# Attention value product reworked: half-block cuts of the band, a second PSUM accumulator, and a hand-managed buffer for transposed probabilities

A Trainium2 kernel in Tile, reviewed for correctness before it was run.

## The reference

~~~python
import math
import jax, jax.numpy as jnp
from jax import lax
import numpy as np
D_MODEL = 1024
BATCH = 1
SEQ = 4096
DEPTH = 1
D_MIX = D_MODEL
D_ATTN = D_MIX // 2
D_POOL = D_MIX - D_ATTN
HEAD_DIM = 64
N_Q_HEADS = D_ATTN // HEAD_DIM
N_KV_HEADS = 2
Q_PER_KV = N_Q_HEADS // N_KV_HEADS
D_KV = N_KV_HEADS * HEAD_DIM
WINDOW = 128
BLOCK = 128
N_BUCKETS = 32
MAX_DISTANCE = 128
POOL_WINDOWS = (2, 4, 8, 16)
N_POOL_GROUPS = len(POOL_WINDOWS)
POOL_GROUP = D_POOL // N_POOL_GROUPS
D_IN = 2 * D_ATTN + 2 * D_KV + 2 * D_POOL
EPS = 1e-6
NEG = -1e30
kernel_name = "hymba_bidir_swa_pool_hybrid"
def rmsnorm(x, g):
    xf = x.astype(jnp.float32)
    y = xf * lax.rsqrt(jnp.mean(xf * xf, axis=-1, keepdims=True) + EPS)
    return (y * g.astype(jnp.float32)).astype(x.dtype)
def t5_bucket(rel):
    nb = N_BUCKETS // 2
    max_exact = nb // 2
    ret = jnp.where(rel > 0, nb, 0)
    n = jnp.abs(rel)
    nf = jnp.maximum(n, 1).astype(jnp.float32)
    large = max_exact + (jnp.log(nf / max_exact) / math.log(MAX_DISTANCE / max_exact)
                         * (nb - max_exact)).astype(jnp.int32)
    large = jnp.minimum(large, nb - 1)
    return ret + jnp.where(n < max_exact, n, large)
def banded_attention(q, k, v, rel_bias, sink):
    B, S = q.shape[0], q.shape[1]
    nb = S // BLOCK
    qb = q.reshape(B, nb, BLOCK, N_KV_HEADS, Q_PER_KV, HEAD_DIM)
    pad = ((0, 0), (BLOCK, BLOCK), (0, 0), (0, 0))
    kp = jnp.pad(k, pad).reshape(B, nb + 2, BLOCK, N_KV_HEADS, HEAD_DIM)
    vp = jnp.pad(v, pad).reshape(B, nb + 2, BLOCK, N_KV_HEADS, HEAD_DIM)
    kw = jnp.concatenate([kp[:, :-2], kp[:, 1:-1], kp[:, 2:]], axis=2)
    vw = jnp.concatenate([vp[:, :-2], vp[:, 1:-1], vp[:, 2:]], axis=2)
    scale = HEAD_DIM ** -0.5
    s = jnp.einsum('bnqkgd,bnskd->bnkgqs', qb, kw).astype(jnp.float32) * scale
    qi = jnp.arange(BLOCK)[:, None]
    kj = jnp.arange(3 * BLOCK)[None, :]
    rel = (kj - BLOCK) - qi
    bias = rel_bias.astype(jnp.float32)[t5_bucket(rel)]
    bias = jnp.transpose(bias, (2, 0, 1)).reshape(N_KV_HEADS, Q_PER_KV, BLOCK, 3 * BLOCK)
    key_pos = jnp.arange(nb)[:, None] * BLOCK - BLOCK + jnp.arange(3 * BLOCK)[None, :]
    valid = (jnp.abs(rel) <= WINDOW)[None] & ((key_pos >= 0) & (key_pos < S))[:, None, :]
    s = jnp.where(valid[None, :, None, None], s + bias[None, None], NEG)
    sk = sink.astype(jnp.float32).reshape(1, 1, N_KV_HEADS, Q_PER_KV, 1, 1)
    m = jnp.maximum(jnp.max(s, axis=-1, keepdims=True), sk)
    p = jnp.exp(s - m)
    p = p / (jnp.sum(p, axis=-1, keepdims=True) + jnp.exp(sk - m))
    o = jnp.einsum('bnkgqs,bnskd->bnqkgd', p.astype(v.dtype), vw)
    return o.reshape(B, S, N_Q_HEADS * HEAD_DIM)
def multiscale_pool(u, pool_w, pool_scale):
    B, S, _ = u.shape
    uf = u.astype(jnp.float32)
    c = jnp.concatenate([jnp.zeros((B, 1, D_POOL), jnp.float32), jnp.cumsum(uf, axis=1)], axis=1)
    t = jnp.arange(S)
    outs = []
    for gi, w in enumerate(POOL_WINDOWS):
        left = w // 2
        right = w - 1 - left
        lo = jnp.maximum(t - left, 0)
        hi = jnp.minimum(t + right + 1, S)
        sl = slice(gi * POOL_GROUP, (gi + 1) * POOL_GROUP)
        cg = c[..., sl]
        mean = (cg[:, hi] - cg[:, lo]) / (hi - lo).astype(jnp.float32)[None, :, None]
        outs.append(mean - uf[..., sl])
    y = jnp.stack(outs, axis=2)
    y = jnp.einsum('bsgc,gcd->bsgd', y, pool_w.astype(jnp.float32)).reshape(B, S, D_POOL)
    return (y * pool_scale.astype(jnp.float32)).astype(u.dtype)
def setup_inputs(seed: int = 0) -> dict:
    key = jax.random.key(seed)
    ks = jax.random.split(key, 10)
    f32 = jnp.float32
    x = jax.random.normal(ks[0], (BATCH, SEQ, D_MODEL), f32)
    pre_norm_g = 1.0 + 0.05 * jax.random.normal(ks[1], (DEPTH, D_MODEL), f32)
    w_in = jax.random.normal(ks[2], (DEPTH, D_MODEL, D_IN), f32) * D_MODEL ** -0.5
    rel_bias = 0.5 * jax.random.normal(ks[3], (N_BUCKETS, N_Q_HEADS), f32)
    attn_sink = 0.5 * jax.random.normal(ks[4], (DEPTH, N_Q_HEADS), f32)
    pool_w = jax.random.normal(ks[5], (DEPTH, N_POOL_GROUPS, POOL_GROUP, POOL_GROUP), f32) * POOL_GROUP ** -0.5
    pool_scale = 1.0 + 0.1 * jax.random.normal(ks[6], (DEPTH, D_POOL), f32)
    w_out = jax.random.normal(ks[7], (DEPTH, D_MIX, D_MODEL), f32) * D_MIX ** -0.5
    post_norm_g = 1.0 + 0.05 * jax.random.normal(ks[8], (DEPTH, D_MODEL), f32)
    return {"x": x, "pre_norm_g": pre_norm_g, "w_in": w_in, "rel_bias": rel_bias,
            "attn_sink": attn_sink, "pool_w": pool_w, "pool_scale": pool_scale,
            "w_out": w_out, "post_norm_g": post_norm_g}
def reference(x, pre_norm_g, w_in, rel_bias, attn_sink, pool_w, pool_scale, w_out, post_norm_g):
    B, S, _ = x.shape
    splits = [D_ATTN, D_ATTN + D_KV, D_ATTN + 2 * D_KV,
              2 * D_ATTN + 2 * D_KV, 2 * D_ATTN + 2 * D_KV + D_POOL]
    for l in range(DEPTH):
        h = rmsnorm(x, pre_norm_g[l])
        proj = jnp.einsum('bsd,de->bse', h, w_in[l])
        q, k, v, g_a, u_p, g_p = jnp.split(proj, splits, axis=-1)
        q = q.reshape(B, S, N_Q_HEADS, HEAD_DIM)
        k = k.reshape(B, S, N_KV_HEADS, HEAD_DIM)
        v = v.reshape(B, S, N_KV_HEADS, HEAD_DIM)
        a = banded_attention(q, k, v, rel_bias, attn_sink[l]) * jax.nn.silu(g_a)
        p = multiscale_pool(u_p, pool_w[l], pool_scale[l]) * jax.nn.silu(g_p)
        mixed = jnp.einsum('bse,ed->bsd', jnp.concatenate([a, p], axis=-1), w_out[l])
        x = x + rmsnorm(mixed, post_norm_g[l])
    return x
_drawn_inputs = setup_inputs
def setup_inputs(seed=0):
    import zlib
    import numpy as np
    out = dict(_drawn_inputs(seed))
    spreads = {}
    factors = {'attn_sink': 8.0}
    for name, (base, spread) in spreads.items():
        noise = np.random.default_rng([zlib.crc32(name.encode()), seed]).standard_normal(out[name].shape)
        drawn = base * np.exp(spread * noise) if base else spread * noise
        out[name] = __import__('jax').numpy.asarray(drawn.astype(out[name].dtype))
    for name, factor in factors.items():
        out[name] = (out[name] * factor).astype(out[name].dtype)
    return out
~~~

## The kernel before

This version passed the check below.

Parts that the change does not touch are left out, as marked.

~~~python
from contextlib import ExitStack
import numpy as np
import concourse.bass as bass
import concourse.tile as tile
from concourse import mybir
from concourse._compat import with_exitstack
F32 = mybir.dt.float32
F16 = mybir.dt.float16
BF16 = mybir.dt.bfloat16
I32 = mybir.dt.int32
AF = mybir.ActivationFunctionType
ALU = mybir.AluOpType
PSUM = bass.MemoryType.PSUM
DRAM = bass.MemoryType.DRAM
P = 128
S = 4096
D = 1024
KT = D // P
T = 512
NM = S // T
NB = S // P
BPM = T // P
NH = 8
PT_BUFS = 3
PN_BUFS = 2
QR = 32
NK = 2 * P + QR
W_BUFS = 6
EPS = 1e-6
NEG = -1e30
NF = 4 * P
FR = 32
A_GP, A_GA, A_U = 0, 4, 8
B_K, B_V, B_Q = 0, 1, 2
SB = 12
O11, O12, O21, O22, OT1, OT2, OT4, OT3 = range(8)
HK = KT // 2
UT = 2 * P
NU = S // UT
H_SCALE = 2.0**9
HALF = 2 * P
X_SQ = 1.0 / (D**0.5 * H_SCALE)
W_SCALE = 2.0**14
QKV_EVAC = 2.0**-13
UP_EVAC = 2.0**-35
GA_SCALE = 2.0**-35
P_SCALE = 2.0**14
@with_exitstack
def hybrid_layer(ctx: ExitStack, tc, io, out):
    nc = tc.nc
    ctx.enter_context(nc.allow_low_precision("float16 pairs that carry a float32"))
    const = ctx.enter_context(tc.tile_pool(name="const", bufs=1))
    comm = ctx.enter_context(tc.tile_pool(name="comm", bufs=2))
    dram = ctx.enter_context(tc.tile_pool(name="dram", bufs=1, space=DRAM))
    gemm = ctx.enter_context(tc.tile_pool(name="gemm", bufs=1, space=PSUM))
    banks = [0]
    def bank(name):
        banks[0] += 1
        return gemm.tile([P, T], F32, name=name, tag=f"acc{banks[0] % 3}")
    g_pre = const.tile([P, KT], F32, name="g_pre")
    nc.sync.dma_start(g_pre, io["g_pre"])
    mhalf = const.tile([P, 1], F32, name="mhalf")
    nc.vector.memset(mhalf, -0.5)
    raw = const.tile([P, W_BUFS, D], F32, name="raw")
    ybig = const.tile([P, 4, D], F32, name="ybig")
    xt = const.tile([P, 3, 2, 2, HK, HALF], F16, name="xt")
    raw16 = raw.rearrange("p s d -> p (s d)").bitcast(F16)
    wb_h = raw16[:, : 6 * D].rearrange("p (j k c) -> p j k c", j=6, k=KT)
    wb_l = raw16[:, 6 * D :].rearrange("p (j k c) -> p j k c", j=6, k=KT)
# ... lines 70 to 74 left out
    sc = const.tile([P, 18], F32, name="sc")
    isc = const.tile([P, 18], F32, name="isc")
    cg = const.tile([P, 8], F32, name="cg")
    usc = const.tile([P, 4], F32, name="usc")
    cga = const.tile([P, 2], F32, name="cga")
    invc = const.tile([P, NH], F32, name="invc")
    negc = const.tile([P, NH], F32, name="negc")
    nsink = const.tile([P, NH], F32, name="nsink")
    rowsc = const.tile([P, KT], F32, name="rowsc")
    sigma = const.tile([P, 1], F32, name="sigma")
    epss = const.tile([P, 1], F32, name="epss")
    psc = const.tile([P, 4], F32, name="psc")
    f_row = dram.tile([NH, 512], F32, name="f_row")
    f_scr = dram.tile([NH, FR + 1, NF], F32, name="f_scr")
    x_scr = dram.tile([NU, P, 2, 2, HK, HALF], F16, name="x_scr")
    rs_scr = dram.tile([NM, T], F32, name="rs_scr")
    yp_scr = dram.tile([NB, P, 4, P], F32, name="yp_scr")
    ga_scr = dram.tile([NB, P, 4, P], F32, name="ga_scr")
    w_scr = dram.tile([8, P, 2, HK, 512], F16, name="w_scr")
    wb_scr = dram.tile([2, P, 2, D], F16, name="wb_scr")
    wq_scr = dram.tile([8, P, 2, 2, 512], F16, name="wq_scr")
    y_scr = dram.tile([NM, 2, P, 2, 2, HK, HALF], F16, name="y_scr")
    def scale_pow(dst, n2, floor, top, op=ALU.add):
        m2 = comm.tile([P, 1], F32, name="m2", tag="m2")
        nc.vector.tensor_reduce(out=m2, in_=n2, axis=mybir.AxisListType.X, op=op)
        m3 = comm.tile([P, 1], F32, name="m3", tag="m3")
# ... lines 101 to 103 left out
        m4 = comm.tile([P, 1], F32, name="m4", tag="m4")
# ... lines 105 to 117 left out
    with ExitStack() as actx:
        pa = actx.enter_context(tc.tile_pool(name="pa", bufs=2))
        pa1 = actx.enter_context(tc.tile_pool(name="pa1", bufs=1))
        psa = actx.enter_context(tc.tile_pool(name="psa", bufs=2, space=PSUM))
        ones16 = pa1.tile([P, P], BF16, name="ones16")
        nc.vector.memset(ones16, 1.0)
        ones32 = pa1.tile([P, P], F32, name="ones32")
        nc.vector.memset(ones32, 1.0)
        wa = pa1.tile([P, 3, 2, 7 * HK, HALF], F16, name="wa")
        cbig = pa1.tile([P, 8, T], F32, name="cbig")
        edge = pa1.tile([P, 4, 16], F32, name="edge")
        pw = pa1.tile([P, 4, P], F32, name="pw")
        wsq = pa1.tile([P, 18], F32, name="wsq")
        osq = pa1.tile([P, KT], F32, name="osq")
# ... lines 132 to 134 left out
        E = mybir.EngineType
# ... lines 136 to 140 left out
        def first_use():
            nc.scalar.activation(pa1.tile([P, 1], F32, name="dummya"), mhalf, AF.Silu)
        def x_load(b):
            nc.sync.dma_start(ybig[:, b], io["x"][b * P : (b + 1) * P, :])
        def x_square(b, eng=None, src=None):
            junk = pa.tile([P, D], BF16, name=f"jk{b}", tag="sq")
            m, i = divmod(b, BPM)
            if i == 0:
                rs_t[m] = pa.tile([P, 2, BPM], F32, name=f"ssq{m}", tag="ssq")
# ... lines 150 to 188 left out
        XB, WB, YB = (2, 1, 0), (0, 2, 1), (1, 0, 2)
# ... lines 190 to 195 left out
        PLACE = {
# ... lines 197 to 199 left out
        def x_nat(b):
            xn_t[b] = pa.tile([P, D], F32, name=f"xn{b}", tag="xn")
# ... lines 202 to 206 left out
        def rs_spread(m):
            rb_t[m] = pa1.tile([P, T], F32, name=f"rb{m}", tag="rb")
# ... lines 209 to 249 left out
        gg = pa.tile([P, KT, P], BF16, name="gg", tag="yt")
# ... lines 251 to 262 left out
        def raw_put(key):
# ... lines 264 to 268 left out
            if raw_wait:
                raw_load(*raw_wait.pop(0))
        def raw_load(key, src):
            if raw_free:
# ... lines 273 to 282 left out
        def w_fold(si):
            nc.vector.tensor_tensor(out=raw_k(si), in0=raw_k(si), in1=gb, op=ALU.mult)
        def w_fold_act(si, part):
            for k in range(4 * part, 4 * part + 4):
                nc.scalar.activation(
# ... lines 288 to 291 left out
        def u_prod(j, half):
            wt = raw_of(("u", j))
            pp = psa.tile([P, 4, P], F32, name=f"wup{j}_{half}", tag="wup", bufs=3)
# ... lines 295 to 308 left out
        def w_square_raw(si):
            t = pa.tile([P, 2, T], F32, name=f"sq{si}", tag="gp", bufs=3)
# ... lines 311 to 314 left out
        def w_norm_raw(si, of):
            first = of not in n2_t
            if first:
                n2_t[of] = psa.tile([P, 2, P], F32, name=f"n2_{of}", tag="n2")
# ... lines 319 to 324 left out
        def w_square(si):
            junk = pa.tile([P, D], BF16, name=f"wj{si}", tag="sq")
            nc.scalar.activation(junk, raw_of(si), AF.Square, accum_out=wsq[:, si : si + 1])
        def norm_prod(name, rhs):
            n2_t[name] = psa.tile([P, KT], F32, name=f"n2_{name}", tag="n2")[:, : rhs.shape[1]]
# ... lines 330 to 468 left out
        def row_load():
            row_t["b"] = pa1.tile([32, NH], F32, name="rbias")
            nc.sync.dma_start(row_t["b"], io["rel_bias"])
            row_t["o"] = pa.tile([32, 512], F32, name="onehot", tag="yt")
            nc.sync.dma_start(row_t["o"], io["onehot"])
        def row_prod():
            row_t["p"] = psa.tile([NH, 512], F32, name="fp", tag="wup", bufs=3)
            nc.tensor.matmul(row_t["p"], row_t["b"], row_t["o"], start=True, stop=True)
        def row_keep():
            row_t["s"] = pa.tile([NH, 512], F32, name="fs", tag="yt")
# ... lines 479 to 486 left out
        def small_loads():
            row_t["sk"] = pa1.tile([P, NH], F32, name="sk")
# ... lines 489 to 492 left out
            row_t["m"] = pa1.tile([P, 3 * P], F32, name="mask")
# ... lines 494 to 552 left out
        def out_square(k):
            junk = pa.tile([P, D], BF16, name=f"oj{k}", tag="sq")
# ... lines 555 to 618 left out
        def u_tile(m, n):
            if (m, n) not in u_t:
                u_t[m, n] = pa.tile([P, 2, T + 16], F32, name=f"u{m}_{n}", tag="u", bufs=3)
            return u_t[m, n]
        def g_tile(m, n):
            if (m, n) not in g_t:
                g_t[m, n] = pa.tile([P, 2, T], F32, name=f"gp{m}_{n}", tag="gp", bufs=3)
            return g_t[m, n]
        def ga_tile(*key):
            if key not in s_t:
                s_t[key] = pa.tile(
# ... lines 630 to 660 left out
        def pool_tile(m, j):
# ... lines 662 to 665 left out
            for lv in range(j + 1):
                n -= 1 << lv
                nxt = pa.tile([P, T + 16], F32, name=f"ws{m}_{j}_{lv}", tag="ws")
# ... lines 669 to 683 left out
            if m == NM - 1 and j > 1:
                t = pa.tile([P, D], F32, name=f"yt{m}_{j}", tag="xn")[:, :T]
            else:
                t = pa.tile([P, T], F32, name=f"yt{m}_{j}", tag="yt")
# ... lines 688 to 713 left out
        def warm_up():
            junk = psa.tile([P, 512], F32, name="warm", tag="wup", bufs=3)
            for n in range(6):
                nc.tensor.matmul(junk, ones16, gg[:, :4], start=(n == 0), stop=(n == 5))
        def weight(si, a, k, slot=None):
            g, r = divmod(si, 4)
            n, c = divmod(r, 2)
# ... lines 721 to 762 left out
        QU, QP, QG = 2, 0, 1
        STEPS = (
# ... lines 765 to 768 left out
        def product(m, op, q):
            name, slot, what = STEPS[op]
            if what == "p1":
                acc_t[m, q, "a"] = gemm.tile([P, 2, HALF], F32, name=f"ch{m}_{q}", tag=f"acc{q}")
            elif what == "c11":
                acc_t[m, q, "b"] = psa.tile(
                    [P, 2, HALF], F32, name=f"pb{m}_{q}", tag="wup", bufs=3
                )
            elif what == "c22":
                acc_t[m, q, "a"] = gemm.tile([P, 2, HALF], F32, name=f"cl{m}_{q}", tag=f"acc{q}")
# ... lines 779 to 797 left out
        def dest(m, q, n, h):
# ... lines 799 to 803 left out
            return ga_tile(m, n, h).rearrange("p (c t) -> p c t", c=2)
        def join(m, q, b, part, n, h):
            c = cbig[:, c_t[m, q, part]].rearrange("p (c t) -> p c t", c=2)
            nc.vector.tensor_tensor(
# ... lines 808 to 811 left out
        def silus(m, q, n, h, src):
            for i in range(2):
# ... lines 814 to 816 left out
                )
        def gates(m, q, part, n, h):
            silus(m, q, n, h, cbig[:, c_t[m, q, part]].rearrange("p (c t) -> p c t", c=2))
            c_free.append(c_t.pop((m, q, part)))
# ... lines 821 to 825 left out
        def plain_ga(m, n, h):
            ga_bank[n, h] = acc = (
                psa.tile([P, 2, HALF], F32, name=f"pg{n}{h}", tag="wup", bufs=3) if n
                else gemm.tile([P, 2, HALF], F32, name=f"pg{n}{h}", tag=f"acc{QG}")
# ... lines 830 to 882 left out
        SLOT = 5.2
        PT = 2.62
        OP = 3 * PT
        MACRO = 7 * OP
# ... lines 887 to 1097 left out
        def load_x_first(u):
            nc.sync.dma_start(xt[:, 1 + u], x_scr[u])
        def q_pair(c, m, d, sums, *parts):
            s1, s2 = Q1 + c, Q1 + c + 2
            at_(m, d - 9.0, w_load, s1, io["w_b"][B_Q + c])
# ... lines 1103 to 1173 left out
    pb = ctx.enter_context(tc.tile_pool(name="pb", bufs=2, reuse_waits="tile"))
    pb1 = ctx.enter_context(tc.tile_pool(name="pb1", bufs=1, reuse_waits="tile"))
    ps_s = ctx.enter_context(tc.tile_pool(name="ps_s", bufs=1, space=PSUM, reuse_waits="tile"))
    ps_o = ctx.enter_context(tc.tile_pool(name="ps_o", bufs=1, space=PSUM, reuse_waits="tile"))
    wo = {
        o: pb1.tile([P, 2, HK, 512], F16, name=f"wo{o}")
# ... lines 1180 to 1182 left out
    RK = 4 * UT
    k_all = pb1.tile([P, 2, RK], F16, name="k_all")
    wq_b = pb1.tile([P, 3, 2, 2, HK, P], F16, name="wq_b")
    p_all = pb1.tile([P, 4, 3 * P], F32, name="p_all")
    q_t, v_t = {}, {}
    def rb(b):
        return NB - 1 - b
    def ru(u):
        return NU - 1 - u
    def x_slot(m, name):
# ... lines 1193 to 1232 left out
    s_bank = [ps_s.tile([P, 2, 512], F32, name=f"s{i}") for i in range(2)]
    def scores(b, half):
        u, tl = b // 2, rb(b) % 2 * P
        kbs = keys(b)
        first = (rb(b) - 1 + kbs[0]) * P
        if 0 < b < NB - 2:
            parts = [(QR * r, QR, QR * r, QR * r + NK) for r in range(P // QR)]
        else:
            parts = [(0, P, 0, len(kbs) * P)]
        s_t[b, half] = s_bank
        for jj in range(2):
            for n, (qi, ki) in enumerate(((0, 0), (1, 0), (0, 1))):
                for r0, nr, lo, hi in parts:
                    k0 = (first + lo) % RK
                    cut = min(hi, lo + RK - k0)
                    for c0, c1, kc in ((lo, cut, k0), (cut, hi, 0)):
                        for gg in range(2 * (c1 > c0)):
                            a = slice(64 * gg, 64 * gg + 64)
                            nc.tensor.matmul(
                                s_bank[jj][r0 : r0 + nr, gg, c0:c1],
                                q_t[u, half][a, qi, jj, tl + r0 : tl + r0 + nr],
                                k_all[a, ki, kc : kc + c1 - c0], start=(n == 0 and c0 == lo),
                                stop=(n == 2 and c1 == hi), skip_group_check=True,
                            )
    def logits(b, half, i):
        kbs = keys(b)
        nk, lo, j0 = len(kbs) * P, kbs[0] * P, 2 * half
        if i == 0:
            nm_t[b, half] = pb.tile([P, 4], F32, name=f"nm{b}_{half}", tag="nm")
            den_t[b, half] = pb.tile([P, 4], F32, name=f"den{b}_{half}", tag="den")
            rd_t[b, half] = pb.tile([P, 2, 4], F32, name=f"rd{b}_{half}", tag="rd")
            p_t[b, half] = p_all
        jj, gg = divmod(i, 2)
        hh, h = 2 * gg + jj, 4 * gg + j0 + jj
        nc.vector.tensor_tensor_reduce(
            out=p_t[b, half][:, hh, :nk], in0=s_t[b, half][jj][:, gg, :nk],
            in1=bias[:, h, lo : lo + nk], scale=negc[:, h : h + 1], scalar=nsink[:, h : h + 1],
            op0=ALU.add, op1=ALU.min, accum_out=nm_t[b, half][:, hh : hh + 1],
        )
    def exps(b, half, i):
        nk = len(keys(b)) * P
        jj, gg = divmod(i, 2)
        hh = 2 * gg + jj
        p = p_t[b, half]
# ... lines 1277 to 1290 left out
    def denominators(b, half):
        den, rd = den_t.pop((b, half)), rd_t[b, half]
        nc.vector.tensor_tensor(out=den, in0=den, in1=rd[:, 1], op=ALU.add)
        nc.vector.reciprocal(rd[:, 0], den)
        nc.vector.tensor_scalar(
            out=rd[:, 0], in0=rd[:, 0], scalar1=P_SCALE, scalar2=None, op0=ALU.mult
        )
    def prob_view(b, half):
        nk = len(keys(b)) * P
        return pn_t[b, half][:, : 8 * nk].rearrange("p (v h k) -> p v h k", v=2, h=4)
    def probs(b, half, i):
        nk = len(keys(b)) * P
        if i == 0:
            pn_t[b, half] = pb.tile(
                [P, 2 * 4 * 3 * P], F16, name=f"pn{b}_{half}", tag="pn", bufs=PN_BUFS
            )
        nc.scalar.activation(
            prob_view(b, half)[:, 0, i], p_t[b, half][:, i, :nk], AF.Copy,
            scale=rd_t[b, half][:, 0, i : i + 1],
        )
    def rests(b, half, i):
        nk = len(keys(b)) * P
        pn4 = prob_view(b, half)
        nc.vector.scalar_tensor_tensor(
            out=pn4[:, 1, i], in0=p_t[b, half][:, i, :nk], scalar=rd_t[b, half][:, 0, i : i + 1],
            in1=pn4[:, 0, i], op0=ALU.mult, op1=ALU.subtract,
        )
    def turn(b, half):
        kbs = keys(b)
        t = pb.tile([P, 2 * 4 * 3, P], F16, name=f"pt{b}_{half}", tag="pt", bufs=PT_BUFS)
        t4 = t[:, : 8 * len(kbs), :]
        nc.sync.dma_start(t4, pn_t[b, half][:, : 8 * len(kbs) * P], transpose=True)
        pt[b, half] = t4.rearrange("p (v g j k) q -> p v g j k q", v=2, g=2, j=2)
    starts = []
    def softmax(b, half, t):
        starts.append(t)
        due(t + 2.8, sinks, b, half)
        due(t + 3.25, sink_exps, b, half)
        for i in range(4):
            due(t + 0.1 + 0.67 * i, logits, b, half, i)
# ... lines 1331 to 1340 left out
    def settled(entries):
# ... lines 1342 to 1344 left out
        last, taken, done = {}, {}, []
        for t, n, fn, args in sorted(entries, key=lambda s: s[:2]):
            if fn in on_dve + on_act + others:
                spans = ()
                if fn is gain11:
                    spans = ((0.05, 4.45, 4.45, 1),)
                elif fn in on_dve:
                    spans = ((0.05, 4.2, 2.85, 2), (0.05, 4.45, 4.45, 1), (0.05, 7.0, 7.0, 99))
                elif fn is rescale:
                    spans = ((-0.6, 6.4, 6.4, 99),)
                elif fn is store_sum:
                    spans = ()
                elif fn in on_act:
                    spans = ((0.75, 3.5, 3.3, 1), (0.75, 6.4, 6.4, 99))
                elif fn is rest_kq and args[-1] is nc.vector:
                    spans = ((0.05, 4.45, 4.45, 1), (0.05, 7.0, 7.0, 99))[args[1] :]
                else:
                    spans = ((3.8, 7.0, 7.0, 99),)
                for i, s in enumerate(starts):
                    for j, (a, b, c, most) in enumerate(spans):
                        n_in = taken.get((i, j, c), 0)
                        if s + a < t < s + b and n_in < most:
                            t = max(t, s + c)
                            taken[i, j, c] = n_in + 1
                            break
                if fn is gate:
                    key = args[0] // 2
                elif fn in (keep_q, rest_q):
                    key = "q"
                elif fn is rest_kq and args[-1] is nc.vector:
                    key = args[:2]
                elif fn in (keep_kq, rest_kq, q_join, q_join3, q_keep):
# ... lines 1377 to 1381 left out
                if fn in (mean, rescale, add_x, store_sum):
                    key = ("end",) + args
                    if fn is mean:
                        t = max(t, last[args[0]] + 0.01)
                    else:
                        t = max(t, last[key] + {rescale: 1.6, add_x: 1.2, store_sum: 4.6}[fn])
                    if fn is store_sum:
                        t = clear(t, 7.0)
                    last[key] = t
# ... lines 1391 to 1395 left out
            elif fn in (load_x, load_ga, pool_in):
                t = clear(t, 4.0 if fn is load_x else 1.0)
            done.append((t, n, fn, args))
        return done
    kv_t = {}
    def proj_k(u, i):
        kv_t[u] = gemm.tile([P, 2, UT], F32, name=f"kv{u}", tag=f"acc{i}")
        project_t(kv_t[u][:, 0], B_K, x_half(u))
    def proj_v(u):
        x = x_half(u)
        av = kv_t[u][:, 1].rearrange("p (b d) -> p b d", b=2)
        for i in range(2):
            n = 0
            for k in range(KT):
                for a, w in ((0, 0), (0, 1), (1, 0)):
                    nc.tensor.matmul(
                        av[:, i], x[:, k // HK, a, k % HK, i * P : (i + 1) * P],
                        wkv[:, w, B_V, k, :],
# ... lines 1414 to 1416 left out
    def k_part(u, i):
        ts = slice(ru(u) * UT % RK, ru(u) * UT % RK + UT)
        return k_all[:, i, ts]
    def v_acc(u):
# ... lines 1421 to 1425 left out
    def keep_v(u):
        v_t[u] = pb.tile([P, 2, 2, P], F16, name=f"vv{u}", tag="v", bufs=3)
        split_h(v_t[u][:, 0], v_acc(u))
    def rest_v(u):
        split_l(v_t[u][:, 0], v_t[u][:, 1], v_acc(u))
        kv_t.pop(u)
    def q_acc(key, bank):
        kv_t[key] = gemm.tile([P, 2, UT], F32, name="aq" + "_".join(map(str, key)), tag=f"acc{bank}")
        return kv_t[key]
    def q_terms(acc, x, slot, first, last):
        w, n = wq(slot), 0
        for k in range(HK):
            for wi, xi in ((0, 0), (1, 0), (0, 1)):
                for jj in range(2):
                    nc.tensor.matmul(
                        acc[:, jj], w[:, wi, jj, k, :], x[:, xi, k, :],
                        start=(first and n == 0), stop=(last and n > 3 * 2 * HK - 3),
                        skip_group_check=True,
                    )
                    n += 1
# ... lines 1446 to 1449 left out
    def q_tile(u, half):
        q_t[u, half] = pb.tile([P, 2, 2, UT], F16, name=f"q{u}_{half}", tag=f"q{half}", bufs=1)
# ... lines 1452 to 1454 left out
    def rest_q(u, half, key):
        q = q_t[u, half]
        split_l(q[:, 0], q[:, 1], kv_t.pop(key))
    def keep_kq(u, half, m, i):
        nc.scalar.copy(q_tile(u, half)[:, 0], kq[m, i])
    def rest_kq(u, half, m, i, eng=nc.gpsimd):
        q = q_t[u, half]
        eng.tensor_tensor(out=q[:, 1], in0=kq.pop((m, i)), in1=q[:, 0], op=ALU.subtract)
    Q_STEPS = {
        "p1": ("X", 0, 0), "p2": ("X", 1, 1), "p6": ("Y", 0, 4), "p5": ("Y", 1, 2),
        "p3": ("Z", 0, 3), "p7": ("Z", 1, 5), "p4": ("W", 1, 6),
    }
    kq = {}
    def q_product(m, what, bank, onto=None):
        name, i, slot = Q_STEPS[what]
        acc = q_acc((m, what), bank) if onto is None else kv_t[m, onto]
        q_terms(acc, x_slot(m, name)[:, i], slot, onto is None, True)
    def q_keep(m):
        kq[m, 1] = pb.tile([P, 2, UT], F32, name=f"kq1_{m}", tag="kq1", bufs=1)
        nc.scalar.mul(kq[m, 1], kv_t[m, "p1"], QKV_EVAC)
    def q_join(m, what, i, o):
        if o == 2 and what == "p5":
            kq[m, 2] = pb.tile([P, 2, UT], F32, name=f"kq2_{m}", tag="kq2", bufs=1)
# ... lines 1478 to 1481 left out
    def q_join3(m):
        acc = kv_t[m, "p3"]
        nc.vector.scalar_tensor_tensor(
            out=acc, in0=kq[m, 2], scalar=1.0 / QKV_EVAC, in1=acc, op0=ALU.mult, op1=ALU.add
        )
    ga_t, o_t = {}, {}
    def load_ga(b):
        ga_t[b] = pb.tile([P, 4, P], F32, name=f"gb{b}", tag="gb", bufs=1)
        nc.sync.dma_start(ga_t[b], ga_scr[rb(b)])
    def values(b):
        kbs = keys(b)
        o_ps = o_t[b] = ps_o.tile([P, 4, P], F32, name=f"o{b}", tag="o")
        last = 3 * len(kbs) - 1
        for half in range(2):
            n = 0
            for i, kb in enumerate(kbs):
                ku, kt = divmod(rb(b) - 1 + kb, 2)
                v = v_t[ru(ku)]
                for vi, pi in ((0, 0), (1, 0), (0, 1)):
                    for g in range(2):
                        a = slice(64 * g, 64 * g + 64)
                        nc.tensor.matmul(
                            o_ps[a, 2 * half : 2 * half + 2], v[:, vi, kt, a],
                            pt[b, half][:, pi, g, :, i, :], start=(n == 0), stop=(n == last),
                        )
                    n += 1
    def gate(b):
        at[b] = pb.tile([P, 4, P], F32, name=f"at{b}", tag="at")
        nc.vector.scalar_tensor_tensor(
            out=at[b], in0=o_t.pop(b), scalar=cga[:, 0:1], in1=ga_t.pop(b), op0=ALU.mult,
            op1=ALU.mult,
        )
    at, yf, y_t, mo_t, z_t, ss_t, xr_t, rs_t = {}, {}, {}, {}, {}, {}, {}, {}
    def spare16(tile, start, n):
        return tile.rearrange("p a k c -> p (a k c)")[:, start : start + n]
    def spare32(tile, i):
        return spare16(tile, 2 * D * i, 2 * D).bitcast(F32)
    def high(u, name, f):
        if u:
            tag = {"12": "s1"}.get(name, name)
            y = pb.tile([P, 4, 2, P], F16, name=f"y{name}_{u}", tag=f"y{tag}", bufs=1)
# ... lines 1523 to 1533 left out
    def a11(u):
        return at[2 * u + 1]
    def a21(u):
        return at[2 * u]
    def a12(u):
        return yf[u, 1]
# ... lines 1540 to 1543 left out
    def pool_in(u, i):
        yf[u, i] = pb.tile([P, 4, P], F32, name=f"yf{i}_{u}", tag=f"yf{i}", bufs=1)
        nc.sync.dma_start(yf[u, i], yp_scr[rb(2 * u + i)])
    def sum1(u):
        yf[u, 2] = pb.tile([P, 4, P], F32, name=f"s1_{u}", tag="s1", bufs=1)
# ... lines 1549 to 1564 left out
    LO, HI = slice(0, 512), slice(512, D)
    last_z = {}
    def last_product(i, name, o, c, first):
        if first:
            n = {(1, 0): 0, (1, 1): 2, (0, 0): 1}.get((i, c))
            last_z[i, c] = (
                gemm.tile([P, 512], F32, name=f"z{i}{c}", tag=f"acc{n}") if n is not None
# ... lines 1572 to 1575 left out
        for k in range(HK):
            for yi, wi in ((0, 0), (0, 1), (1, 0)):
                nc.tensor.matmul(
                    last_z[i, c], y[:, k, yi, :], wo[o][:, wi, k, :],
                    start=(first and n == 0), stop=(not first and n == 3 * HK - 1),
                    skip_group_check=True,
                )
                n += 1
# ... lines 1584 to 1588 left out
    def last_square(i, c):
        junk = pb.tile([P, 512], BF16, name=f"jkz{i}{c}", tag="junk", bufs=1)
# ... lines 1591 to 1594 left out
    def product(u, name, o, tag, acc=None):
        y = y_t.pop((u, name))
        if acc is None:
            z_t[u, tag] = gemm.tile([P, 512], F32, name=f"m{name}_{u}", tag=f"acc{tag}")
# ... lines 1599 to 1607 left out
    def open_unit(u):
        if u > 1:
            mo_t[u] = [pb.tile([P, D], F32, name=f"mo{u}_0", tag="mo0", bufs=2)]
# ... lines 1611 to 1614 left out
        ss_t[u] = pb.tile([P, 4], F32, name=f"ss{u}", tag="ss")
    def begin(u, bank=0):
        open_unit(u)
        nc.scalar.copy(mo_t[u][0][:, HI], z_t[u, bank])
    def open_second(u):
        mo_t[u].append(pb.tile([P, D], F32, name=f"mo{u}_1", tag="mo1", bufs=1))
    def square(u, i, c, bank=None):
        junk = pb.tile([P, 512], BF16, name=f"jkb{u}_{i}{c}", tag="junk", bufs=1)
        src = mo_t[u][i][:, (LO, HI)[c]] if bank is None else z_t[u, bank]
        nc.scalar.activation(
            junk, src, AF.Square, scale=2.0**-5, accum_out=ss_t[u][:, 2 * i + c : 2 * i + c + 1]
        )
    def gain11(u, bank=0):
        nc.vector.tensor_tensor(
            out=mo_t[u][0][:, LO], in0=z_t[u, bank], in1=gpost[:, LO], op=ALU.mult
        )
    def gain(u, i, cs, eng=nc.gpsimd):
        mo = mo_t[u][i][:, cs]
        eng.tensor_tensor(out=mo, in0=mo, in1=gpost[:, cs], op=ALU.mult)
    def add(u, dst, src, bank):
        (i, c), (k, e) = dst, src
        mo = mo_t[u]
        nc.vector.tensor_tensor(out=mo[i][:, c], in0=z_t[u, bank], in1=mo[k][:, e], op=ALU.add)
    def load_xr(u, i):
        b = 2 * u + 1 - i
        xr_t[b] = spare32(wb_h, b - 1) if b else spare32(wb_l, 0)
        nc.sync.dma_start(xr_t[b], io["x"][rb(b) * P : (rb(b) + 1) * P, :])
    def mean(u, i):
        ss = ss_t[u]
        ms = pb.tile([P, 1], F32, name=f"ms{u}_{i}", tag="ms")
# ... lines 1645 to 1648 left out
        rs_t[u, i] = pb.tile([P, 1], F32, name=f"rs{u}_{i}", tag="rs")
# ... lines 1650 to 1658 left out
    def add_x(u, i):
        b = rb(2 * u + 1 - i)
        nc.gpsimd.dma_start(mo_t[u][i], io["x"][b * P : (b + 1) * P, :], accum_op=ALU.add)
    def store_sum(u, i):
        b = rb(2 * u + 1 - i)
        nc.sync.dma_start(out[b * P : (b + 1) * P, :], mo_t[u][i])
    def store(u, i, cs):
        b = 2 * u + 1 - i
        nc.sync.dma_start(out[rb(b) * P : (rb(b) + 1) * P, cs], xr_t[b][:, cs])
    def load_wo(o):
        nc.sync.dma_start(wo[o], w_scr[o])
    now = [0.0]
    dummy = pb1.tile([P, 1], F32, name="dummy")
    def pe(us, fn, *args):
        due(now[0], fn, *args)
        now[0] += us
        return now[0]
    free = [0.0, 0.0]
    def visit(b, half):
        now[0] = max(now[0], free[0])
        t = max(pe(1.1, scores, b, half), free[1])
        softmax(b, half, t)
        free[:] = t + 2.9, t + 7.9
    def do_kv(u, i=2, late=0.0, k_high=0.0, k_low=0.5):
        pe(2.6, proj_k, u, i)
        t = pe(2.8, proj_v, u)
        due(t - 2.8 + late + k_high, keep_k, u)
        due(t - 2.8 + late + k_low, rest_k, u)
        due(t + late, keep_v, u)
        due(t + 0.5 + late, rest_v, u)
    def do_q(u, half, i):
        t = pe(5.3, proj_q, u, half, i)
        due(t, keep_q, u, half, (u, half))
        due(t + 0.6, rest_q, u, half, (u, half))
    def attend(b):
        t = pe(2.1, values, b)
        due(t, gate, b)
        if b % 2:
            pair(t + 0.8, b // 2, "11", a11)
        else:
            if b == NB - 2:
                sums(b // 2, t + 6.0, 4.0)
            else:
                sums(b // 2, t + 3.9)
    M = 2.6
    def mix_p1(u, f):
        due(pe(M, product, u, "11", O11, f), begin, u, f)
    def mix_p4(u, f):
        pe(M, product, u, "22", OT4, f)
    def mix_p2(u, f):
        t = pe(M, product, u, "12", O21, f, True)
        due(t, square, u, 0, 0, f)
        due(t + 0.1, gain11, u, f)
    def mix_p6(u, f):
        due(pe(M, product, u, "s2", OT2, f), add, u, (0, HI), (0, HI), f)
    def mix_p7(u, f, f4):
        t = pe(M, product, u, "s3", OT3, f)
        due(t - 0.1, open_second, u)
        due(t, add, u, (1, HI), (0, HI), f)
# ... lines 1718 to 1720 left out
    def mix_p5(u, f):
        t = pe(M, product, u, "s1", OT1, f)
        due(t, add, u, (1, HI), (1, HI), f)
        due(t + 0.7, square, u, 1, 1)
        due(t + 1.4, gain, u, 1, HI)
        finish(u, 1, t + 4.0)
    def mix_p3(u, f):
        t = pe(M, product, u, "s4", O22, f, True)
        due(t, add, u, (0, HI), (0, HI), f)
        due(t + 0.7, square, u, 0, 1)
# ... lines 1731 to 1748 left out
    due(3.1, load_ga, NB - 1)
    for n, o in enumerate((O11, O21, OT2, OT4)):
        due((4.0, 9.0, 32.0, 40.0)[n], load_wo, o)
    for slot in (4, 5, 6):
# ... lines 1753 to 1757 left out
    do_q(u, 1, 1)
    due(pe(2.6, q_product, 1, "p1", 0), q_keep, 1)
    due(now[0], load_x, 1, "Y")
    visit(NB - 1, 1)
# ... lines 1762 to 1766 left out
    now[0] += 0.9
    attend(NB - 1)
    due(now[0] + 1.0, load_ga, NB - 2)
    visit(NB - 2, 1)
# ... lines 1771 to 1774 left out
    for m in range(1, NM):
        ua, ub = NU - 2 * m, NU - 1 - 2 * m
        visit(2 * ua + 1, 0)
        if m > 1:
            mix_p5(ua + 2, 0)
            turn_12(ua + 1, now[0] + 0.1)
            mix_p1(ua + 1, 1)
            mix_p3(ua + 2, 0)
        else:
            due(now[0], load_wo, OT3)
            mix_p1(ua + 1, 1)
            due(pe(M, q_product, m, "p6", 2), q_join, m, "p6", 1, 1)
        attend(2 * ua + 2)
        due(now[0] + 2.0, load_ga, 2 * ua + 1)
        visit(2 * ua + 1, 1)
        mix_p2(ua + 1, 1)
        if m > 1:
            due(now[0], load_x, m, "Z")
            due(pe(M, q_product, m, "p1", 0), q_keep, m)
            due(pe(M, q_product, m, "p6", 2), q_join, m, "p6", 1, 1)
        visit(2 * ua, 0)
        quads_in(ua, now[0] + 9.0 * (m == 1))
        if m == 1:
            due(now[0], load_wo, OT1)
            due(now[0] + 4.0, load_wo, O22)
        t = pe(M, q_product, m, "p2", 0, "p1")
        due(t, keep_q, ub, 0, (m, "p1"))
        due(t + 0.6, rest_q, ub, 0, (m, "p1"))
        def rest_of_12():
            t = pe(M, q_product, m, "p3", 1)
            due(t, q_join3, m)
            due(t + 0.7, keep_q, ub, 1, (m, "p3"))
            due(t + 1.3, rest_q, ub, 1, (m, "p3"))
        if m > 1:
            mix_p6(ua + 1, 1)
        due(pe(M, q_product, m, "p5", 2), q_join, m, "p5", 1, 2)
        if m == 1:
            mix_p6(ua + 1, 0)
        attend(2 * ua + 1)
        due(now[0] + 2.0, load_ga, 2 * ua)
        visit(2 * ua, 1)
        due(now[0] + 5.0, load_x, m, "W")
        rest_of_12()
        mix_p4(ua + 1, 0)
        turn_22(ua, now[0])
        mix_p7(ua + 1, 2, 0)
        visit(2 * ub + 1, 0)
        mix_p5(ua + 1, 1)
        turn_12(ua, now[0] + 0.1)
        mix_p1(ua, 0)
        mix_p3(ua + 1, 1)
        attend(2 * ua)
        due(now[0] + 2.0, load_ga, 2 * ub + 1)
        visit(2 * ub + 1, 1)
        due(now[0] + 4.5, load_x, m + 1, "X")
        do_kv(ub - 1, 2, 0.0, 0.7, 1.9)
        mix_p2(ua, 0)
        visit(2 * ub, 0)
        quads_in(ub, now[0])
        t = pe(M, q_product, m, "p7", 1)
        due(t, q_join, m, "p7", 2, 2)
        due(t + 2.0, load_x, m + 1, "Y")
        mix_p6(ua, 0)
        mix_p4(ua, 2)
        attend(2 * ub + 1)
        due(now[0] + 2.0, load_ga, 2 * ub)
        visit(2 * ub, 1)
        kq_eng = nc.vector if m + 1 == NM else nc.gpsimd
        due(now[0], keep_kq, ub - 1, 1, m, 2)
        due(now[0] + 0.6, rest_kq, ub - 1, 1, m, 2, kq_eng)
        t = pe(M, q_product, m, "p4", 1, "p7")
        due(t, q_join, m, "p7", 1, 1)
        due(t + 0.7, keep_kq, ub - 1, 0, m, 1)
        due(t + 1.3, rest_kq, ub - 1, 0, m, 1, kq_eng)
        if m + 1 < NM:
            do_kv(ub - 2, 0, 0.0, 1.2, 1.9)
            turn_22(ub, now[0])
            mix_p7(ua, 1, 2)
    plan[:] = settled(plan)
    z = now[0]
    V, G = nc.vector, nc.gpsimd
# ... lines 1856 to 1870 left out
    def ending(u, i, tm, tr, split=False):
        at_(tm, mean, u, i)
        if u > 1:
# ... lines 1874 to 1876 left out
            return
        for n, cs in enumerate((LO, HI) if split else (slice(0, D),)):
            at_(tr + 0.7 * n, residual, u, i, cs)
            at_(tr + 1.3 + 0.7 * n, store, u, i, cs)
# ... lines 1881 to 1884 left out
    at_(6.3, product, 1, "11", O11, 0)
    at_(8.9, product, 2, "s4", O22, 1, True)
    at_(11.5, values, 2)
    at_(13.6, scores, 1, 1)
    at_(14.7, product, 1, "22", OT4, 2)
    at_(17.3, product, 1, "12", O21, 0, True)
    at_(19.9, scores, 0, 0)
    at_(20.8, product, 1, "s2", OT2, 1)
    at_(23.4, product, 1, "s3", OT3, 0)
    at_(26.0, scores, 0, 1)
    at_(26.9, product, 1, "s1", OT1, 1)
    at_(29.5, values, 1)
    at_(31.6, product, 1, "s4", O22, 1, True)
    at_(34.2, last_product, 1, "22", O21, 0, True)
    at_(36.8, last_product, 1, "22", O22, 1, True)
    at_(39.4, last_product, 0, "12", O21, 0, True)
    at_(42.0, last_product, 0, "12", O22, 1, True)
    at_(44.6, values, 0)
    at_(45.9, last_product, 0, "11", O11, 0, False)
    at_(48.5, last_product, 0, "11", O12, 1, False)
# ... lines 1905 to 1970 left out
    E = mybir.EngineType
# ... lines 1972 to 1992 left out
def kernel(x, pre_norm_g, w_in, rel_bias, attn_sink, pool_w, pool_scale, w_out, post_norm_g):
# ... lines 1994 to 2022 left out
    io = {
        n: nc.dram_tensor(f"in_{n}", a.shape, mybir.dt.from_np(a.dtype), kind="ExternalInput").ap()
        for n, a in arrays.items()
    }
    out = nc.dram_tensor("out_0", (S, D), F32, kind="ExternalOutput").ap()
# ... lines 2028 to 2032 left out
~~~

## The change

The band of 128 leaves a 64 by 64 corner of zeros in each outer key block, so the value product can skip it for interior blocks. Queries 0..63 take key blocks 0 and 1 whole plus the first 64 rows of block 2. Queries 64..127 take blocks 1 and 2 whole plus the last 64 rows of block 0. Both halves of the heads go through one matmul by keeping all transposed probabilities in one tile, `pt_all`, with three hand-managed slots. The upper queries accumulate in a borrowed `acc` bank so that the two 64-row products land in different banks, and the planned time falls from 2.1 to 1.8 per block.

~~~diff
--- before.py
+++ after.py
@@ -21,8 +21,9 @@
 NB = S // P
 BPM = T // P
 NH = 8
 PT_BUFS = 3
+QH = 64
 PN_BUFS = 2
 QR = 32
 NK = 2 * P + QR
 W_BUFS = 6
@@ -1314,12 +1315,14 @@
         nc.vector.scalar_tensor_tensor(
             out=pn4[:, 1, i], in0=p_t[b, half][:, i, :nk], scalar=rd_t[b, half][:, 0, i : i + 1],
             in1=pn4[:, 0, i], op0=ALU.mult, op1=ALU.subtract,
         )
+    pt_all = pb1.tile([P, PT_BUFS, 2 * 4 * 3, P], F16, name="pt_all")
+    pt_free, slot_t = list(range(PT_BUFS)), {}
     def turn(b, half):
         kbs = keys(b)
-        t = pb.tile([P, 2 * 4 * 3, P], F16, name=f"pt{b}_{half}", tag="pt", bufs=PT_BUFS)
-        t4 = t[:, : 8 * len(kbs), :]
+        slot_t[b, half] = pt_free.pop(0)
+        t4 = pt_all[:, slot_t[b, half], : 8 * len(kbs), :]
         nc.sync.dma_start(t4, pn_t[b, half][:, : 8 * len(kbs) * P], transpose=True)
         pt[b, half] = t4.rearrange("p (v g j k) q -> p v g j k q", v=2, g=2, j=2)
     starts = []
     def softmax(b, half, t):
@@ -1487,9 +1490,43 @@
     ga_t, o_t = {}, {}
     def load_ga(b):
         ga_t[b] = pb.tile([P, 4, P], F32, name=f"gb{b}", tag="gb", bufs=1)
         nc.sync.dma_start(ga_t[b], ga_scr[rb(b)])
-    def values(b):
+    def values_cut(b, bank):
+        o_ps = ps_o.tile([P, 4, P], F32, name=f"o{b}", tag="o")
+        p_ps = gemm.tile([P, 512], F32, name=f"ob{b}", tag=f"acc{bank}")
+        o_lo = o_ps.rearrange("p h q -> p (h q)")[:, : 4 * QH].rearrange("p (h q) -> p h q", q=QH)
+        o_hi = p_ps[:, : 4 * QH].rearrange("p (h q) -> p h q", q=QH)
+        s0, s1 = sorted(s01 := [slot_t[b, half] for half in range(2)])
+        o_t[b] = o_lo, o_hi, s01 != [s0, s1]
+        p = pt_all[:, s0 : s1 + 1 : s1 - s0].rearrange(
+            "p s (v g j k) q -> p v g s j k q", v=2, g=2, j=2
+        )
+        terms = ((0, 0), (1, 0), (0, 1))
+        lo, hi, whole = slice(0, QH), slice(QH, P), slice(0, P)
+        groups = (
+            [(0, n, kb, whole) for n in range(3) for kb in (0, 1)]
+            + [(1, n, kb, whole) for n in range(3) for kb in (1, 2)],
+            [c for n in range(3) for c in ((0, n, 2, lo), (1, n, 0, hi))],
+        )
+        begun = set()
+        for part, cuts in enumerate(groups):
+            for m, (side, n, kb, rows) in enumerate(cuts):
+                ku, kt = divmod(rb(b) - 1 + kb, 2)
+                vi, pi = terms[n]
+                for g in range(2):
+                    a = slice(64 * g, 64 * g + 64)
+                    nc.tensor.matmul(
+                        (o_lo, o_hi)[side][a], v_t[ru(ku)][rows, vi, kt, a],
+                        p[rows, pi, g, :, :, kb, (lo, hi)[side]],
+                        start=(side, g) not in begun, stop=(part == 1 and m >= len(cuts) - 2),
+                        skip_group_check=True,
+                    )
+                    begun.add((side, g))
+    def values(b, bank=None):
+        pt_free.extend(slot_t[b, half] for half in range(2))
+        if bank is not None:
+            return values_cut(b, bank)
         kbs = keys(b)
         o_ps = o_t[b] = ps_o.tile([P, 4, P], F32, name=f"o{b}", tag="o")
         last = 3 * len(kbs) - 1
         for half in range(2):
@@ -1506,12 +1543,23 @@
                         )
                     n += 1
     def gate(b):
         at[b] = pb.tile([P, 4, P], F32, name=f"at{b}", tag="at")
-        nc.vector.scalar_tensor_tensor(
-            out=at[b], in0=o_t.pop(b), scalar=cga[:, 0:1], in1=ga_t.pop(b), op0=ALU.mult,
-            op1=ALU.mult,
-        )
+        o, ga = o_t.pop(b), ga_t.pop(b)
+        parts = [(o, slice(0, 4), slice(0, 4), slice(0, P))]
+        if isinstance(o, tuple):
+            hs = [slice(0, 4)], [slice(0, 4)]
+            if o[2]:
+                hs = [slice(0, 2), slice(2, 4)], [slice(2, 4), slice(0, 2)]
+            parts = [
+                (o[side], hi, ho, qs)
+                for side, qs in ((1, slice(QH, P)), (0, slice(0, QH))) for hi, ho in zip(*hs)
+            ]
+        for o_part, hi, ho, qs in parts:
+            nc.vector.scalar_tensor_tensor(
+                out=at[b][:, ho, qs], in0=o_part[:, hi], scalar=cga[:, 0:1], in1=ga[:, ho, qs],
+                op0=ALU.mult, op1=ALU.mult,
+            )
     at, yf, y_t, mo_t, z_t, ss_t, xr_t, rs_t = {}, {}, {}, {}, {}, {}, {}, {}
     def spare16(tile, start, n):
         return tile.rearrange("p a k c -> p (a k c)")[:, start : start + n]
     def spare32(tile, i):
@@ -1689,10 +1737,10 @@
     def do_q(u, half, i):
         t = pe(5.3, proj_q, u, half, i)
         due(t, keep_q, u, half, (u, half))
         due(t + 0.6, rest_q, u, half, (u, half))
-    def attend(b):
-        t = pe(2.1, values, b)
+    def attend(b, bank=None):
+        t = pe(2.1 if bank is None else 1.8, values, b, bank)
         due(t, gate, b)
         if b % 2:
             pair(t + 0.8, b // 2, "11", a11)
         else:
@@ -1783,9 +1831,9 @@
         else:
             due(now[0], load_wo, OT3)
             mix_p1(ua + 1, 1)
             due(pe(M, q_product, m, "p6", 2), q_join, m, "p6", 1, 1)
-        attend(2 * ua + 2)
+        attend(2 * ua + 2, 2 if m > 1 else None)
         due(now[0] + 2.0, load_ga, 2 * ua + 1)
         visit(2 * ua + 1, 1)
         mix_p2(ua + 1, 1)
         if m > 1:
@@ -1809,9 +1857,9 @@
             mix_p6(ua + 1, 1)
         due(pe(M, q_product, m, "p5", 2), q_join, m, "p5", 1, 2)
         if m == 1:
             mix_p6(ua + 1, 0)
-        attend(2 * ua + 1)
+        attend(2 * ua + 1, 0 if m > 1 else None)
         due(now[0] + 2.0, load_ga, 2 * ua)
         visit(2 * ua, 1)
         due(now[0] + 5.0, load_x, m, "W")
         rest_of_12()
@@ -1822,9 +1870,9 @@
         mix_p5(ua + 1, 1)
         turn_12(ua, now[0] + 0.1)
         mix_p1(ua, 0)
         mix_p3(ua + 1, 1)
-        attend(2 * ua)
+        attend(2 * ua, 0)
         due(now[0] + 2.0, load_ga, 2 * ub + 1)
         visit(2 * ub + 1, 1)
         due(now[0] + 4.5, load_x, m + 1, "X")
         do_kv(ub - 1, 2, 0.0, 0.7, 1.9)
@@ -1835,9 +1883,9 @@
         due(t, q_join, m, "p7", 2, 2)
         due(t + 2.0, load_x, m + 1, "Y")
         mix_p6(ua, 0)
         mix_p4(ua, 2)
-        attend(2 * ub + 1)
+        attend(2 * ub + 1, 0)
         due(now[0] + 2.0, load_ga, 2 * ub)
         visit(2 * ub, 1)
         kq_eng = nc.vector if m + 1 == NM else nc.gpsimd
         due(now[0], keep_kq, ub - 1, 1, m, 2)
~~~

## The check

The check is the build for the chip, then a run in the instruction-level simulator with its race detector on. The run must end, and the outputs must be finite and agree with the reference within bounds. The ways it can end:

A. it passes
B. a data race: two accesses to the same memory (SBUF, PSUM or DRAM) that nothing orders, a PSUM bank conflict among them
C. a semaphore race: a wait that different increments can meet, or an increment or clear that is not ordered with a wait and can change what the wait sees
D. deadlock or hang: instructions wait on each other for ever, whether the build finds the cycle, the simulator stops, or the run times out
E. NaN or inf turns up in an output or on the way
F. wrong values: finite, but they differ from the reference by more than the check allows
G. a read of memory that was never written or still holds another tile's data, or an access out of bounds
H. the build refuses the kernel: no space, an operand or instruction that the hardware rules do not allow, or a check of the builder such as low-precision accumulation
I. the chip stops the program with an error

## The review, before the run

**Least trusted: the borrowed bank in `attend(2 * ua, 0)`.** The pool `gemm` has one buffer per tag `acc0`, `acc1` and `acc2`. A new tile of a tag can be written only after every access to the previous tile of that tag. Each call that passes a bank was followed through the loop.

- `attend(2 * ua + 2, 2 if m > 1 else None)`: `acc1` holds p1 of `mix_p1(ua + 1, 1)` and `acc0` has `mix_p3`. `acc2` was last read by the second add of the previous trip's `mix_p7(ua, 1, 2)`. Free.
- `attend(2 * ua + 1, 0 if m > 1 else None)`: `acc0` held q's p1 and p2. `keep_q` and `rest_q` read it about 5 us earlier. Free.
- `attend(2 * ub + 1, 0)`: `acc0` held `mix_p6(ua, 0)`, read once by its `add`. `acc1` holds p7 and `acc2` holds p4, so 0 is the right choice.
- `attend(2 * ua, 0)`: the code before it is `mix_p1(ua, 0)`, `mix_p3(ua + 1, 1)`. `mix_p1` creates `z_t[ua, 0]` on `acc0`, and `begin` copies it. That copy is not its last use.
  - After `visit` and `do_kv` comes `mix_p2(ua, 0)`, which calls `product, u, "12", O21, f, True`. With `acc` set no tile is made, so p2 accumulates onto p1 in the same `acc0` tile. `square` and `gain11` then read it.

So `ob{2*ua}` wants `acc0` while p1 is still open there. Its first `o_hi` matmul waits for the release of `z_t[ua, 0]`. That release waits for p2 matmuls that the code places later on the same engine. This holds on every trip, m = 1 to 7; the first is b = 28. By symmetry with the first half of the loop, bank 2 was the free one.

If the tensor engine follows the planned order, this is a cycle. p2 itself needs only `yf[u, 1]` and weights, not this block's values. A scheduler free to hoist p2 above the stalled product could therefore escape with a delay. The omitted lines do not show whether order is pinned.

**Slots of `pt_all`.** Emission order is visit(b,0), values(b+1), visit(b,1), visit(b-1,0), values(b). At most (b+1,0), (b+1,1) and (b,0) are live, which is three for `PT_BUFS = 3`. `pt_free.pop(0)` never meets an empty list, in the tail either: values(2) at 11.5 precedes scores(1,1) at 13.6, and values(1) at 29.5 precedes turn(0,1) at 37.4. A reused slot is the same tile region, so write-after-read is tracked. Size is unchanged at 3 × 6144 bytes per partition.

**Band algebra.** Query 63 with key 320 gives rel = 129, and query 64 with key 63 gives rel = -129. Both are masked, so the skipped corners are exact zeros. All cut blocks, b = 28 down to 3, have three key blocks.

**Layout.** `s0 : s1 + 1 : s1 - s0` picks both slots for distances 1 and 2. The moving operand is [K, 2, 2, 64] and the output is [64, 4, 64], 256 columns each. When slots are in reverse order, `o[2]` makes `gate` swap head pairs (0:2 to 2:4 and back). All of `at[b]` is written.

**PSUM flags.** `start` is set once per (side, g). Each such matmul covers all 256 columns on its own two quadrants, and every later one writes the same columns. By the PSUM page, `first_mm` clears per bank and quadrant, so the two g do not disturb each other.

**Row tiles.** The 64-row products use rows 0..63 into `o_lo` and 64..127 into `o_hi`. These are separate banks; the PSUM page says that different row tiles are not able to access the same PSUM bank at the same time. Partition starts are 0 or 64, already used by `scores`.

**Gate.** Each instruction has one PSUM input, all dtypes are fp32, and no unwritten columns are read.

**Numerics.** The same three fp16-pair terms are summed, minus zeros.

Chances: A 0.27, B 0.03, C 0.01, D 0.59, E 0.01, F 0.03, G 0.02, H 0.03, I 0.01.
Forecast: D.

## The result

The version deadlocked.

~~~text
DeadlockException: Deadlock detected!
Tile ob28_7360 (needed by I-7373, InstMatmult from kernel.py::1518) is waiting for a slot of tag 'acc0' of pool 'gemm' (bufs=1); all of that tag's slots are held by m11_14_7304.
Tile gb27_7485 (needed by I-7486, InstDMACopy from kernel.py::1493) is waiting for a slot of tag 'gb' of pool 'pb' (bufs=1); all of that tag's slots are held by gb28_7163.
If the tiles on a line above must be live at the same time, raise bufs= for their tag or give some of them another tag.
  line 2076, in kernel: with tile.TileContext(nc, schedule_with_timeline_sim=True) as tc:
~~~

## The repair

A later version passed the same check. Against the failing version:

~~~diff
--- before.py
+++ after.py
@@ -1536,35 +1536,37 @@
                 v = v_t[ru(ku)]
                 for vi, pi in ((0, 0), (1, 0), (0, 1)):
                     for g in range(2):
                         a = slice(64 * g, 64 * g + 64)
                         nc.tensor.matmul(
                             o_ps[a, 2 * half : 2 * half + 2], v[:, vi, kt, a],
                             pt[b, half][:, pi, g, :, i, :], start=(n == 0), stop=(n == last),
                         )
                     n += 1
+    def gated(b, o, hi, ho, qs):
+        nc.vector.scalar_tensor_tensor(
+            out=at[b][:, ho, qs], in0=o[:, hi], scalar=cga[:, 0:1], in1=ga_t[b][:, ho, qs],
+            op0=ALU.mult, op1=ALU.mult,
+        )
+    def gate_side(b, side):
+        if side:
+            at[b] = pb.tile([P, 4, P], F32, name=f"at{b}", tag="at")
+        qs = (slice(0, QH), slice(QH, P))[side]
+        hs = [slice(0, 4)], [slice(0, 4)]
+        if o_t[b][2]:
+            hs = [slice(0, 2), slice(2, 4)], [slice(2, 4), slice(0, 2)]
+        for hi, ho in zip(*hs):
+            gated(b, o_t[b][side], hi, ho, qs)
     def gate(b):
+        if isinstance(o_t[b], tuple):
+            return gate_side(b, 0)
         at[b] = pb.tile([P, 4, P], F32, name=f"at{b}", tag="at")
-        o, ga = o_t.pop(b), ga_t.pop(b)
-        parts = [(o, slice(0, 4), slice(0, 4), slice(0, P))]
-        if isinstance(o, tuple):
-            hs = [slice(0, 4)], [slice(0, 4)]
-            if o[2]:
-                hs = [slice(0, 2), slice(2, 4)], [slice(2, 4), slice(0, 2)]
-            parts = [
-                (o[side], hi, ho, qs)
-                for side, qs in ((1, slice(QH, P)), (0, slice(0, QH))) for hi, ho in zip(*hs)
-            ]
-        for o_part, hi, ho, qs in parts:
-            nc.vector.scalar_tensor_tensor(
-                out=at[b][:, ho, qs], in0=o_part[:, hi], scalar=cga[:, 0:1], in1=ga[:, ho, qs],
-                op0=ALU.mult, op1=ALU.mult,
-            )
+        gated(b, o_t[b], slice(0, 4), slice(0, 4), slice(0, P))
     at, yf, y_t, mo_t, z_t, ss_t, xr_t, rs_t = {}, {}, {}, {}, {}, {}, {}, {}
     def spare16(tile, start, n):
         return tile.rearrange("p a k c -> p (a k c)")[:, start : start + n]
     def spare32(tile, i):
         return spare16(tile, 2 * D * i, 2 * D).bitcast(F32)
     def high(u, name, f):
         if u:
             tag = {"12": "s1"}.get(name, name)
             y = pb.tile([P, 4, 2, P], F16, name=f"y{name}_{u}", tag=f"y{tag}", bufs=1)
@@ -1734,18 +1736,20 @@
         due(t - 2.8 + late + k_low, rest_k, u)
         due(t + late, keep_v, u)
         due(t + 0.5 + late, rest_v, u)
     def do_q(u, half, i):
         t = pe(5.3, proj_q, u, half, i)
         due(t, keep_q, u, half, (u, half))
         due(t + 0.6, rest_q, u, half, (u, half))
     def attend(b, bank=None):
         t = pe(2.1 if bank is None else 1.8, values, b, bank)
+        if bank is not None:
+            due(t, gate_side, b, 1)
         due(t, gate, b)
         if b % 2:
             pair(t + 0.8, b // 2, "11", a11)
         else:
             if b == NB - 2:
                 sums(b // 2, t + 6.0, 4.0)
             else:
                 sums(b // 2, t + 3.9)
     M = 2.6
@@ -1865,19 +1869,19 @@
         rest_of_12()
         mix_p4(ua + 1, 0)
         turn_22(ua, now[0])
         mix_p7(ua + 1, 2, 0)
         visit(2 * ub + 1, 0)
         mix_p5(ua + 1, 1)
         turn_12(ua, now[0] + 0.1)
         mix_p1(ua, 0)
         mix_p3(ua + 1, 1)
-        attend(2 * ua, 0)
+        attend(2 * ua, 2)
         due(now[0] + 2.0, load_ga, 2 * ub + 1)
         visit(2 * ub + 1, 1)
         due(now[0] + 4.5, load_x, m + 1, "X")
         do_kv(ub - 1, 2, 0.0, 0.7, 1.9)
         mix_p2(ua, 0)
         visit(2 * ub, 0)
         quads_in(ub, now[0])
         t = pe(M, q_product, m, "p7", 1)
         due(t, q_join, m, "p7", 2, 2)
~~~

## Which parts matter

Each of these was run through the same check:

- only the part of the repair at lines 1874 to 1874 (from `attend(2 * ua, 0)`) of the failing version: passed the check

## Why

**The fault.** Pool `gemm` has `bufs=1`, so each of the tags `acc0`, `acc1` and `acc2` has one slot. `attend(2 * ua, 0)` asks for `acc0` while the output product of unit `ua` still holds it, half summed.

**The trip.** `NU` = 4096 / 256 = 16. At `m = 1`, `ua` = 14 and `ub` = 13. The two earlier calls of that trip pass `None`, so `attend(2 * ua, 0)` is the first to borrow a bank, for block 28.

**Code order.**

1. `mix_p1(ua, 0)` opens the holder, `m11_14`, on `acc0`. `begin` copies it into the upper half (`HI`) of `mo_t[u][0]`; the tile stays in use.
2. `attend(2 * ua, 0)` creates the waiter, `ob28`, on `acc0`.
3. After `visit(2 * ub + 1, 1)` and `do_kv(ub - 1, 2, 0.0, 0.7, 1.9)` comes `mix_p2(ua, 0)`. Its `product, u, "12", O21, f, True` adds onto `m11_14`; `square` and `gain11` then read it.

The holder is opened before the waiter, but its last users come after the waiter. `ob28` waits for the release of `m11_14`, and that release waits for `mix_p2`, which had not completed when the build gave up.

**The instruction.** `values_cut` first emits 3 × 2 × 2 = 12 matmuls into `o_lo`, and the 13th is the first that writes `o_hi`. With consecutive numbering after `ob28_7360`, the 13th is I-7373, the instruction named. Line 1518, counted from the hunk header, is the `nc.tensor.matmul` in `values_cut`.

**The second message line follows from the first.** `load_ga` of block 28 fills `gb28` first in code order. `gate(28)` is its reader and also needs `ob28`. The load of `gb27`, which comes later, waits for the one `gb` slot. `gb28` is not released until `gate(28)` has run, so this wait hangs on the first. Raising `bufs` for `gb` would leave the `acc0` wait in place (not run).

**The repair.** The line that counts is `attend(2 * ua, 2)`; run alone, it passed the check. It is a cure, because it moves the waiter to a bank that is free:

- Before it, `acc2` holds the product of `mix_p7(ua + 1, 2, 0)`. The one `add` shown that reads it, in `mix_p7`, is planned well before this point.
- After it, `do_kv(ub - 1, 2, ...)` takes `acc2` and for that slot waits for the accesses to `ob28`, the last of which are the reads in `gate(28)`; as shown, these need nothing from that later product.

`mix_p2` can then finish its sum on `acc0` undisturbed.

The rest of the repair (`gated`, `gate_side`, and the extra `due(t, gate_side, b, 1)`) is not needed to pass. It lets the upper queries be gated as a step of their own, which may return the borrowed bank sooner; no run shows its effect. It does not touch which bank is asked for, so by itself it should leave the deadlock (not run).

**Not settled.** The message does not list `mix_p2`'s matmuls, so it does not show why they were not moved ahead of the stalled matmul. Engine order, a dependency added in lines left out, or a queue stalled behind `gb27` could each explain it. The same call would meet a holder of the same kind in later trips, but the build stopped at this one.

## On a chip

No program was built, so nothing ran on a chip, but the conflict is real. If the wait were kept in a tensor queue in which `mix_p2` follows the stalled matmul, it would never be met, since the Trainium skill's PSUM page says matmuls start and complete in program order. Without the wait, in code order and by the same page, the `start` matmuls of `ob28` would clear the bank's written bits, overwrite the first 256 columns of the open sum and set the bits of those columns again. `mix_p2`, continuing the sum without a new `start`, would then add onto block 28's values in those columns and overwrite the first product in the other 256: wrong numbers, with no error raised for the lost sum.

## The review in hindsight

The review was right, and named the line, the tag, the holder and the first block. The deciding step was to follow the tile past its first reader: "That copy is not its last use." It then read the `True` in `product, u, "12", O21, f, True` as accumulation onto the same `acc0` tile, later in the code than `attend(2 * ua, 0)`. It also named bank 2 as free, which the run of that one line bears out.

It left one door open: "A scheduler free to hoist p2 above the stalled product could therefore escape with a delay." The build did not escape, and the lines shown do not explain why, so that doubt was fair. One small gap: it did not follow the stall on to the single `gb` slot, where `load_ga` of the next block waits behind `gate`, the second line of the message.

## What to carry to other kernels

When a change borrows a slot of a tag with one buffer, list the current holder's every later use, including products that accumulate onto it, and not only its first copy out. If any of those uses comes after the borrower in the code, the borrower waits for work behind it, and the build can end in a deadlock. Check each call site separately: here three of the four borrowing calls were left as they were, and changing the bank of the fourth was enough. In a message with several waits, find the one that the others hang on before raising any `bufs`.
